# A change to a kernel

A Trainium2 kernel in raw Bass. Each change is traced through the code before it is run; then its result is given, and at the end why.

## The inputs

From the reference program:

~~~python
D_MODEL = 1024
BATCH = 1
SEQ = 512
DEPTH = 1
CHUNK = 64
A_HEADS = D_MODEL // 128
A_HEAD_DIM = 64
A_LEFT_CHUNKS = 8
A_BAND = A_LEFT_CHUNKS + 1
A_MAX_REL = 128
B_HEADS = D_MODEL // 128
B_Q_LORA = D_MODEL // 4
B_KV_LORA = D_MODEL // 8
B_NOPE = 64
B_ROPE = 32
B_V_DIM = 64
B_QK_DIM = B_NOPE + B_ROPE
ROPE_THETA = 10000.0
Q_BLOCK = 128
A_WIDTH = A_HEADS * A_HEAD_DIM
B_WIDTH = B_HEADS * B_V_DIM
D_MIX = A_WIDTH + B_WIDTH
IN_COLS = 3 * A_WIDTH + B_Q_LORA + B_KV_LORA + B_ROPE
D_FF = ((8 * D_MODEL // 3 + 127) // 128) * 128
EPS = 1e-6
NEG_INF = -1e30
CONV_WIDTH = D_MODEL // 2
RWKV_WIDTH = D_MODEL - CONV_WIDTH
RWKV_HEAD = 64
RWKV_HEADS = RWKV_WIDTH // RWKV_HEAD
CONV_K = 31
DECAY_LORA = 64
A_LORA = 64
GATE_LORA = 160
D_FF_2 = 2816
FFN_CONV_K = 3
N_RWKV_IN = 3 * RWKV_WIDTH + DECAY_LORA + A_LORA + GATE_LORA
N_IN = 2 * CONV_WIDTH + N_RWKV_IN
RMS_EPS = 1e-6
LN_EPS = 1e-5
LNX_EPS = 64e-5
_drawn_inputs = setup_inputs
def setup_inputs(seed=0):
    out = dict(first_inputs(seed))
    for name, value in second_inputs(seed + 1).items():
        if name != "x":
            out[name + "_2"] = value
    return out
def setup_inputs(seed=0):
    import zlib
    import numpy as np
    out = dict(_drawn_inputs(seed))
    spreads = {}
    factors = {'mix_norm': 4.59,
     'a_q_norm': 8.0,
     'a_k_norm': 8.0,
     'b_q_lat_norm': 8.0,
     'b_kv_lat_norm': 7.97,
     'b_q_nope_norm': 8.0,
     'b_q_rope_norm': 8.0,
     'b_k_nope_norm': 8.0,
     'b_k_rope_norm': 8.0,
     'ffn2_norm': 2.696,
     'mix_pre_g_2': 2.737,
     'mix_post_g_2': 3.769,
     'conv_dw_b_2': 7.093,
     'conv_ln_g_2': 15.96,
     'conv_ln_b_2': 37.096,
     'w2_2': 5.873,
     'k_k_2': 39.82,
     'k_a_2': 3.992,
     'lnx_g_2': 18.68,
     'lnx_b_2': 50.85,
     'ffn_pre_g_2': 2.869,
     'ffn_post_g_2': 4.144,
     'ffn_dw_b_2': 7.506}
    for name, (base, spread) in spreads.items():
        noise = np.random.default_rng([zlib.crc32(name.encode()), seed]).standard_normal(out[name].shape)
        drawn = base * np.exp(spread * noise) if base else spread * noise
        out[name] = __import__('jax').numpy.asarray(drawn.astype(out[name].dtype))
    for name, factor in factors.items():
        out[name] = (out[name] * factor).astype(out[name].dtype)
    return out
~~~

## The kernel

This version passes the check below. Parts that the changes do not touch are left out, as marked.

~~~python
from contextlib import ExitStack
import numpy as np
import concourse.bass as bass
from concourse import mybir
P = 128
T = 512
NT = T // P
D = 1024
KD = D // P
DFF = 2816
KF = DFF // P
CH = 64
NC = T // CH
RING = 4
SLAB = KD * P
# ... lines 16 to 18 left out
EPS = 1e-6
# ... lines 20 to 25 left out
SLABS = [("gu1", 2 * KF), ("down1", 24), ("in1", 16), ("uq", 2), ("ukv", 1), ("out1", 8),
         ("gu2", 2 * KF), ("down2", 24), ("in2", 23), ("out2", 8), ("up", 2 * KF), ("down3", 24)]
def starts(items):
    at, n = {}, 0
    for name, count in items:
        at[name] = n
        n += count
    return at, n
SLAB_AT, N_SLABS = starts(SLABS)
# ... lines 35 to 55 left out
RK_STEPS = ["tv", "tk tb tq", "ar+p0", "mr+mt", "q0", "q1 p1", "x", "p2+r1", "q2", "r2 q3", "r3", "rt1", "y1", "r4",
            "rt2", "y2", "r5", "w+z", "g+rho", "hd", "y", "d"]
def recurrence_plan():
    plan, made, unit = {}, 0, 0
    first = RK_STEPS.index("q0") + 1
    order = [(0, step) for step in RK_STEPS[:-1]] + [(1, step) for step in RK_STEPS[:first]] + [(0, RK_STEPS[-1])] + \
        [(1, step) for step in RK_STEPS[first:]]
    for half, step in order:
        for g in range(2):
            for item in step.split():
# ... lines 66 to 68 left out
                for i, name in enumerate(parts):
                    plan[half, name, g] = (made, unit % 6, i, len(parts))
                unit += len(parts)
    return plan
# ... lines 73 to 80 stand in the diff
    s = p[:, None] % CH
    c = {
# ... lines 83 to 100 left out
    rope = np.stack([np.cos(ang).T[j], np.sin(ang).T[j] * sign], 1).astype(np.float32)
    return (*tables, np.ascontiguousarray(rope))
def build(nc, x_in, slabs, ada_in, vec_in, both_in, block1_in, block2_in, rope_in, relb_in, lora_in, g2b_in,
          y_out):
    ctx = ExitStack()
    with ctx:
        base = -(-nc.sbuf_base // 64) * 64
        cursor = [base]
        def place(name, cols, dt=F32, offset=None):
            if offset is None:
                offset = cursor[0]
                cursor[0] += -(-4 * cols // 64) * 64
            return nc.alloc_sbuf_tensor_at(name, [P, cols], dt, offset=offset)
        def tiles(t, n, w=T):
            return t[:, 0:n * w].rearrange("p (n w) -> p n w", n=n)
        xT_t = place("xT", KD * T)
        h_at = cursor[0]
        hi_t, lo_t = place("h_hi", KD * T, F32R), place("h_lo", KD * T, F32R)
        w_at = cursor[0]
# ... lines 120 to 138 stand in the diff
            return tiles(place(name, n * w, dt, offset=arena + 4 * T * at), n, w)
        qa, ka, qn, kn = slot("qa", 0, 4), slot("ka", 4, 4), slot("qn", 8, 4), slot("kn", 12, 4)
        qr, kr, va = slot("qr", 16, 2), slot("kr", 18, 1), slot("va", 19, 4)
        cq, ckv = slot("cq", 23, 2), slot("ckv", 25, 1)
        cq_hi, cq_lo = slot("cq_hi", 26, 2, F32R), slot("cq_lo", 28, 2, F32R)
        ckv_hi, ckv_lo = slot("ckv_hi", 30, 1, F32R), slot("ckv_lo", 31, 1, F32R)
# ... lines 145 to 150 stand in the diff
        in_h = tiles(place("in_h", 2 * KD * T, offset=h_at), 2 * KD)
        conv_in, conv_out, conv_gate = tiles(arena_t, 4, T + 32), in_arena[:, 5:9, :], in_arena[:, 9:10, :]
# ... lines 153 to 176 left out
        bank = [bank_pair[i // 2][:, T * (i % 2):T * (i % 2) + T] for i in range(8)]
        def vec(k, j=0, n=1):
            return vec_t[:, VEC_AT[k] + j:VEC_AT[k] + j + n]
        def const(k):
            for t, at, cols in ((both_t, BOTH_AT, BOTH_COLS), (block1_t, BLOCK1_AT, BLOCK1_COLS),
                                (block2_t, BLOCK2_AT, BLOCK2_COLS)):
                if k in at:
                    return t[:, at[k]:at[k] + dict(cols)[k]]
# ... lines 185 to 187 left out
        gp = {"mixpost": mod_t[:, 64:72], "ffnpost": mod_t[:, 72:80]}
        shf = {"mixpre": mod_t[:, 0:8], "ffnpre": mod_t[:, 24:32]}
# ... lines 190 to 196 stand in the diff
        d_end, omka = [small_t[:, 28 + 16 * half:44 + 16 * half] for half in range(2)], small_t[:, 232:236]
        sems = {}
        def S(name):
            if name not in sems:
                sems[name] = ctx.enter_context(nc.semaphore(name))
            return sems[name]
# ... lines 203 to 215 left out
        def shift_rows(m):
            return slice(0, 32) if m == 2 else slice(0, P)
        def conv_slab(j):
            return 3 + 2 * j
# ... lines 220 to 225 stand in the diff
            if conv_slab(4) <= m < 23:
                return SLAB_AT["in2"] + mu_of(m - 8)
            return n
# ... lines 229 to 242 left out
        def tap_source(k, j):
            return conv_in[:, j, 2 + k:2 + k + T]
        def made_at(half, name, g):
            _, b, part, parts = RK_PLAN[half, name, g]
# ... lines 247 to 262 stand in the diff
            return t64.unsqueeze(1).to_broadcast([P, NC, CH])
        block = ctx.enter_context(nc.Block())
        @block.sync
        def _(sp):
            for dst, src in ((both_t, both_in), (vec_t, vec_in)):
                sp.dma_start(dst[:, :], src).then_inc(S("tables_in"), 16)
            for h in range(2):
                sp.dma_start(xT[:, 4 * h:4 * h + 4, :], x_in[:, 4 * h:4 * h + 4, :]).then_inc(S(f"x_in{h}"), 16)
                for r in (2 * h, 2 * h + 1):
# ... lines 272 to 278 stand in the diff
            for n in range(reordered * RING, after * RING):
                sp.wait_ge(S("slab_done"), n + 1 - RING)
                sp.dma_start(w_raw[:, n % RING, :], slabs[slab_source(n)]).then_inc(S(f"w_raw_in{n % RING}"), 16)
            with sp.Fori(after, N_LOADS // RING) as i:
                for r in range(RING):
                    sp.wait_ge(S("slab_done"), i * RING + (r + 1 - RING))
                    sp.dma_start(w_raw[:, r, :], slabs[i * RING + r]).then_inc(S(f"w_raw_in{r}"), 16)
# ... lines 286 to 290 left out
        def _(pool):
# ... lines 292 to 294 left out
                nc.gpsimd.tensor_scalar(w_hi[:, r, :], w_raw[:, r, :], 1.0, 1.0, ALU.mult, ALU.mult).then_inc(S("w_hi"), 1)
                pool.wait_ge(S("w_hi"), n + 1)
                nc.gpsimd.tensor_tensor(w_lo[:, r, :], w_raw[:, r, :], w_hi[:, r, :], ALU.subtract).then_inc(S("w_split"), 1)
            def normalise(t):
                _, _, L = pair_step(t)
# ... lines 300 to 302 left out
                    nc.gpsimd.tensor_scalar(p, p, of_step(row_sum, t)[:, e:e + 1], None, ALU.mult).then_inc(S("probs_normed"), 1)
            def add(name, src):
# ... lines 305 to 310 stand in the diff
                for r in range(RING):
# ... lines 312 to 320 stand in the diff
                split(n, n % RING, 16 * (n // RING + 1))
            added = (SLAB_AT["up"] + 3) // RING
# ... lines 323 to 334 left out
        def _(pe):
            mm = nc.tensor.matmul
            def passes(out, hi, lo, rhs_hi, rhs_lo, start, stop):
                mm(out, hi, rhs_hi, start=start, stop=False, skip_group_check=True)
                mm(out, hi, rhs_lo, start=False, stop=False, skip_group_check=True)
                return mm(out, lo, rhs_hi, start=False, stop=stop, skip_group_check=True)
            def product(out, n, r, act_h, act_l, ks=range(KD), first=0, start=True, stop=True, wait_k=None, at_slab=0):
                pe.wait_ge(S("w_split"), n + 1)
                for i, k in enumerate(ks):
                    if wait_k is not None:
                        wait_k(k)
                    w = slice(P * (at_slab + i), P * (at_slab + i) + P)
                    hi, lo = w_hi[:, r, w], w_lo[:, r, w]
                    a, b = start and i == 0, stop and i == len(ks) - 1
                    last = passes(out, hi, lo, act_h[:, first + k, :], act_l[:, first + k, :], a, b)
                return last
            def first_two(at, wait_k, wait_bank, late=None):
                for k in range(KD):
                    if late == "mix" and k == 5:
                        norm_stats(late)
                    for n in range(2):
                        if k == 0:
                            wait_bank(n)
                            pe.wait_ge(S("w_split"), at + n + 1)
                        if n == 0:
                            wait_k(k)
                        w, r = slice(P * k, P * k + P), (at + n) % RING
                        last = passes(bank[n], w_hi[:, r, w], w_lo[:, r, w], h_hi[:, k, :], h_lo[:, k, :], k == 0, k == KD - 1)
                        if k == KD - 1:
                            last.then_inc(S("slab_done"), 1)
                if late == "mix":
                    norm_spread(late)
                elif late:
                    norm_stats(late)
            def turned_passes(out, act_h, act_l, k, t, r, half, start, stop):
                tok, w = slice(P * t, P * t + P), slice(T * half, T * half + T)
                mm(out, act_h[:, k, tok], w_hi[:, r, w], start=start, stop=False, skip_group_check=True)
                mm(out, act_h[:, k, tok], w_lo[:, r, w], start=False, stop=False, skip_group_check=True)
                return mm(out, act_l[:, k, tok], w_hi[:, r, w], start=False, stop=stop, skip_group_check=True)
            def stat(out, square, mask, start, width):
                for t in range(NT):
                    last = mm(out[:, width * t:width * t + width], square[:, P * t:P * t + P], mask,
                              start=start and t == 0, stop=True, skip_group_check=True)
                return last
            def spread(out, cols, heads):
                w = P // heads
                for t in range(NT):
                    for e in range(heads):
                        c = cols[:, heads * t + e:heads * t + e + 1].to_broadcast([P, w])
                        if heads == 1:
                            last = nc.tensor.transpose(out[:, P * t:P * t + P], c, ident)
                        else:
                            last = mm(out[w * e:w * e + w, P * t:P * t + P], c, ident, start=True, stop=True,
                                      skip_group_check=True)
                return last
# ... lines 390 to 409 left out
            def after_norm(name):
                q = HI_AT[name]
                return lambda k: pe.wait_ge(S("norm_lo"), 8 * q + k + 1)
# ... lines 413 to 426 left out
            def down(name, o, done, done_at, norm):
# ... lines 428 to 443 left out
                if norm == "mixpre":
                    gained_stats()
                    pe.wait_ge(S("both_rs"), 1)
                    spread(bank[6], both_rs, 1).then_inc(S("both_spread"), 1)
                    pe.wait_ge(S("norm_rs"), NORMS.index(norm) + 1)
                    spread(bank[5], n_rs, 1).then_inc(S("norm_spread"), 1)
                else:
                    norm_spread(norm)
# ... lines 452 to 548 stand in the diff
            def scores(t):
                p, qb, L = pair_step(t)
# ... lines 551 to 558 stand in the diff
                    pe.wait_ge(S("row_nmax"), t - 1)
                if p < 4:
                    for e in range(2):
                        e64 = slice(CH * e, CH * e + CH)
                        mm(out[e][:, 0:L], qa[e64, p, qs], ka[e64, p, 0:L], start=True, stop=True).then_inc(S("scores"), 1)
# ... lines 564 to 568 left out
                for e in range(2):
                    at = 32 * ((2 * p + e) % 4)
                    e32 = slice(at, at + 32)
                    mm(out[e][:, 0:L], qr[e32, p // 2, qs], kr[e32, 0, 0:L], start=False, stop=True,
                       skip_group_check=True, tile_position=(at, 0)).then_inc(S("scores"), 1)
# ... lines 574 to 582 left out
            def values(t):
# ... lines 584 to 589 left out
                for kt in range(qb + 1):
                    for e in range(2):
                        h = 2 * (p % 4) + e
                        last = mm(bank[values_bank(p)][CH * e:CH * e + CH, P * qb:P * qb + P], v[:, kt, CH * h:CH * h + CH],
                                  probT[t % 2][:, e, P * kt:P * kt + P], start=qb == 0 and kt == 0, stop=kt == qb,
                                  skip_group_check=True)
                last.then_inc(S("values"), 1)
            scores(0)
            at = SLAB_AT["out1"]
            def out1_begun(m):
                pe.wait_ge(S("row_nmax"), 8 * NT - 1 + m // 2)
                if m == 0:
# ... lines 602 to 608 stand in the diff
                if 2 <= i < 8 * NT + 2:
# ... lines 610 to 614 left out
            for k in (6, 7):
                pe.wait_ge(S("o_lo"), k + 1)
                for m in range(3):
                    last = product(bank[m], at + m, (at + m) % RING, h_hi, h_lo, ks=(k,), start=False, stop=k == 7, at_slab=k)
# ... lines 619 to 912 left out
        def _(act):
# ... lines 914 to 987 left out
            act.wait_ge(S("rope_in"), 16)
            f(silc, silc, ACT.Silu).then_inc(S("silu_c"), 1)
            gate_up("gu1", 0)
            norm_squares("mix", xT, lambda j: act.wait_ge(S("x_new"), j + 1))
# ... lines 992 to 1021 stand in the diff
                if t >= 4:
                    act.wait_ge(S("probs_normed"), 2 * (t - 3))
                for e in range(2):
                    p = prob[:, 2 * (t % 4) + e, 0:L]
                    f(p, p, ACT.Exp, bias=of_step(row_nmax, t)[:, e:e + 1],
# ... lines 1027 to 1037 stand in the diff
            for i in range(8 * NT + 4):
                if 3 <= i < 8 * NT + 3:
# ... lines 1040 to 1042 left out
                if i < 8 * NT:
                    softmax(i)
                    p, qb, _ = pair_step(i)
# ... lines 1046 to 1067 left out
            def gate_in(j):
                act.wait_ge(S("slab_done"), SLAB_AT["in2"] + conv_slab(j) + 2)
# ... lines 1070 to 1072 left out
            def move(name, dst, g, half, scale=1.0):
                act.wait_ge(S("rk_mm"), RK_PLAN[half, name, g][0])
# ... lines 1075 to 1083 stand in the diff
                    G, i, b = LORA[n]
                    act.wait_ge(S("lora_mm"), n + 1)
                    if i < 2:
                        dst, bias = (rk_w, rk_a)[i][G // 2][:, G % 2, :], vec(("w0", "a0")[i], G)
                        f(dst, bank[b], ACT.Sigmoid, bias=bias).then_inc(S("lora_out"), 1)
# ... lines 1089 to 1211 left out
        def _(dve):
            v = nc.vector
            step = [0]
            def link(ins):
                step[0] += 1
                ins.then_inc(S("vector_step"), 1)
                dve.wait_ge(S("vector_step"), step[0])
# ... lines 1219 to 1335 left out
            for j in range(KD):
# ... lines 1337 to 1339 left out
                if j % 2:
                    n = j // 2
                    dve.wait_ge(S("w_hi"), n + 1)
                    v.tensor_tensor(w_lo[:, n, :], w_raw[:, n, :], w_hi[:, n, :], ALU.subtract).then_inc(S("w_split"), 1)
            for j in range(1, 7):
                sum_squares("ffn1", j)
            late_rs("ffn1", tmp[:, 0, :])
            dve.wait_ge(S("silu_c"), 1)
# ... lines 1348 to 1424 stand in the diff
                    dve.wait_ge(S("rope_in"), 32)
# ... lines 1426 to 1430 left out
            def score_max(t):
                p, _, L = pair_step(t)
                for e in range(2):
                    dve.wait_ge(S("scores"), 2 * t + e + 1)
                    b = 2 * (p % 2) + e
# ... lines 1436 to 1442 stand in the diff
                    last = v.tensor_tensor_reduce(out=prob[:, 2 * (t % 4) + e, 0:L], in0=bank[2 * (t % 2) + e][:, 0:L],
                                                  in1=added, scale=1.0, scalar=LOWEST, op0=ALU.add, op1=ALU.max,
# ... lines 1445 to 1450 left out
            def keep_turned(t):
                _, _, L = pair_step(t)
                dve.wait_ge(S("turned1"), t + 1)
                if t >= 2:
                    dve.wait_ge(S("values"), t - 1)
                v.tensor_copy(probT[t % 2][:, 1, 0:L], bank[5][:, 0:L]).then_inc(S("probT1"), 1)
            def out_lo(p):
                dve.wait_ge(S("o_hi"), p + 1)
                v.tensor_tensor(h_lo[:, p, :], bank[values_bank(p)][:, :], h_hi[:, p, :], ALU.subtract).then_inc(S("o_lo"), 1)
# ... lines 1460 to 1472 stand in the diff
                late_lo("ffn2", j)
# ... lines 1474 to 1483 left out
            def shifted(m):
                r, dst = shift_rows(m), shift_tile(m)
# ... lines 1486 to 1499 left out
            def prepare(half, g):
                G = 2 * half + g
# ... lines 1502 to 1519 left out
            def bonus(half, g):
                G = 2 * half + g
# ... lines 1522 to 1643 left out
            def out(half):
                r_, y_, d_ = of_half(rk_r, half), y_of[half], d_of[half]
                for g in range(2):
                    G = 2 * half + g
# ... lines 1648 to 1745 left out
    kr = win[:, 1920:1952]
    in1 = np.concatenate([win[:, 1536:1920], kr, kr, kr, kr, win[:, 0:1536]], 1)
    values = in1[:, 1536:].reshape(4, 2, P, T).transpose(0, 2, 1, 3).reshape(4, P, SLAB)
    uq = w["b_w_uq"].reshape(256, 8, 96)
    uq = np.concatenate([uq[:, :, :64].reshape(256, 512), uq[:, :, 64:].reshape(256, 256)], 1)
    uq = padded(_slabs(uq).reshape(2, 3, P, 2 * P).transpose(0, 2, 1, 3).reshape(2, P, 6 * P))
    ukv = w["b_w_ukv"].reshape(P, 8, 128)
    ukv = np.concatenate([ukv[:, :, :64].reshape(P, 512), ukv[:, :, 64:].reshape(P, 512)], 1)[None]
    w2 = w["w_in_2"]
    rw, zero = w2[:, 1024:], np.zeros((D, 96), np.float32)
    cols = [rw[:, 1536:1664], rw[:, 1664:1792], np.concatenate([rw[:, 1792:1824], zero], 1)]
# ... lines 1757 to 1765 left out
    slabs = np.concatenate([
        gate_up(w["ffn1_w_gate"], w["ffn1_w_up"]), down(w["ffn1_w_down"]), _slabs(in1[:, :1536]), values, uq, ukv, _slabs(w["w_out"]),
        gate_up(w["ffn2_w_gate"], w["ffn2_w_up"]), down(w["ffn2_w_down"]), _slabs(np.concatenate(cols, 1)),
        _slabs(w["w_out_2"]), gate_up(w["w_up_2"][:, :DFF], w["w_up_2"][:, DFF:]), down(w["w_down_2"]),
        np.zeros((N_LOADS - N_SLABS, P, SLAB), np.float32)])
# ... lines 1771 to 1792 left out
    both, block1, block2, rope = constants()
# ... lines 1794 to 1811 left out
~~~

## The check

Each version is built for the chip and then run in the instruction-level simulator with its race detector on. The run must end, and the outputs must be finite and agree with the reference within bounds. A version can fail by a data race, a semaphore race, a deadlock, NaN or inf, wrong values, a read of memory that it has not written, or a refusal by the build. The simulator fills memory that was never written with NaN and refuses most reads of bytes that still belong to an earlier tile. The race detector takes semaphore waits and drains, with what follows from them, as order. Queue order serves between TensorE's matmuls and transposes, except in the row-tile case below; on another engine it does not order a compute instruction's write after an earlier compute instruction's read, whatever the distance. It also counts as data races, when nothing orders them, two engines on one PSUM bank and 32-partition quadrant, reads included; two matmuls from different row tiles of one tiling mode into one bank and quadrant; and two Pool instructions in which different Q7 cores both read or both write the same 16 partitions, the cores being counted from each operand's start partition. A wait on an engine's compute instruction covers its earlier compute instructions. Most reads of SBUF or PSUM bytes last written under another tensor's name are refused, padding included.

## Change 1, to the kernel above

~~~diff
--- before.py
+++ after.py
@@ -73,8 +73,29 @@
 RK_PLAN = recurrence_plan()
 LORA = [(G, i, 4 + i) for G in range(4) for i in range(2)] + [(G, 2, 4 + n % 2) for n, G in enumerate((0, 1, 3, 2))]
 LORA_AT = {(G, i): n + 1 for n, (G, i, _) in enumerate(LORA)}
-IN1_RAW = ["cq0", "cq1", "ckv0", "kr0"] + [f"qa{j}" for j in range(4)] + [f"ka{j}" for j in range(4)]
-LATENT_RAW = ["qn0", "qn1", "qn2", "qn3", "qr0", "qr1", "kn0", "kn1", "kn2", "kn3"]
+IN1_ORDER = [0, 1, 2, 3, 4, 5, "uq0", 6, "uq1", 7, "ukv", 8, 9, 10, 11, 12, 13, 14, 15]
+IN1_POS = {unit: SLAB_AT["in1"] + i for i, unit in enumerate(IN1_ORDER)}
+IN1_FROM = [SLAB_AT["in1"] + u if isinstance(u, int) else SLAB_AT["uq"] + ("uq0", "uq1", "ukv").index(u) for u in IN1_ORDER]
+IN1_NAMES = ["cq0", "cq1", "ckv0", "kr0"] + [f"qa{j}" for j in range(4)] + [f"ka{j}" for j in range(4)]
+LATENTS = {"uq0": ["qn0", "qn1", "qn2"], "uq1": ["qn3", "qr0", "qr1"],
+           "ukv": ["kn0", "kn1", "kn2", "kn3", "vb0", "vb1", "vb2", "vb3"]}
+MADE, NORMED = {}, {}
+for _unit in IN1_ORDER[:15]:
+    for _name in LATENTS.get(_unit, [IN1_NAMES[_unit]] if isinstance(_unit, int) else []):
+        MADE[_name] = len(MADE)
+        if _name[:2] != "vb":
+            NORMED[_name] = len(NORMED)
+NORM_GROUP = {name: max(i - 1, 0) for name, i in NORMED.items()}
+N_HEAD_NORMS = len(NORMED) - 1
+def names_of(unit):
+    return LATENTS.get(unit, [IN1_NAMES[unit]] if unit in range(12) else [])
+SUMS_AFTER = {2: ["cq0", "cq1"], 3: ["ckv0"], 4: ["kr0"], 5: ["qa0"], "uq0": ["qa1"], 6: ["qn0", "qn1", "qn2"], "uq1": ["qa2"],
+              "kn3": ["qn3", "qr0", "qr1", "qa3"], 9: ["kn0", "kn1", "kn2", "kn3"], 12: ["ka0", "ka1", "ka2", "ka3"]}
+ROOTS_AFTER = {2: ["cq1"], 4: ["ckv0", "kr0"], "uq0": ["qa0", "qa1"], "uq1": ["qn0", "qn1", "qn2", "qa2"],
+               "ukv": SUMS_AFTER["kn3"], 9: SUMS_AFTER[9], 12: SUMS_AFTER[12]}
+APPLIED_AFTER = {3: ["cq0", "cq1"], 5: ["ckv0", "kr0"], 6: ["qa0", "qa1"], 7: ["qn0", "qn1", "qn2", "qa2"],
+                 8: SUMS_AFTER["kn3"], 10: SUMS_AFTER[9], 12: SUMS_AFTER[12]}
+LOWS_AFTER = {8: [], 9: ["ka0", "ka1"], 10: [], 11: ["ka3"], "kn": ["ka2"]}
 def constants():
     p = np.arange(P)
     t = np.arange(CH)
@@ -120,19 +141,25 @@
         wraw_t, whi_t = place("w_raw", RING * SLAB), place("w_hi", RING * SLAB, F32R)
         wlo_t = place("w_lo", RING * SLAB, F32R, offset=w_at)
         adaw_t, silc_t = place("adaw", 2 * SLAB), place("silc", SLAB)
+        tmp_at = cursor[0]
         tmp_t = place("tmp", 6 * T)
+        tmp_r = place("tmp_r", 6 * T, F32R, offset=tmp_at)
         vec_t, both_t = place("vec", N_VEC), place("both", N_BOTH)
         block_at = cursor[0]
         block2_t = place("block2", N_BLOCK2)
         block1_t = place("block1", N_BLOCK1, offset=block_at)
         mod_t, small_t = place("mod", 48 + 32), place("small", 256)
+        g2b_at = cursor[0]
         g2b_t = place("g2b", T)
+        masks_t = place("masks", 3 * P, F32R, offset=g2b_at)
+        ones_t = place("ones_of_masks", 3 * P, offset=g2b_at)
         arena = cursor[0]
         acth_t, actl_t = place("act_hi", KF * T, F32R), place("act_lo", KF * T, F32R)
         assert cursor[0] <= nc.sbuf_usable_end, (cursor[0], nc.sbuf_usable_end)
         xT, h_hi, h_lo = tiles(xT_t, KD), tiles(hi_t, KD), tiles(lo_t, KD)
         w_raw, w_hi, w_lo = (tiles(t, RING, SLAB) for t in (wraw_t, whi_t, wlo_t))
-        tmp = tiles(tmp_t, 6)
+        tmp, tmp_r = tiles(tmp_t, 6), tiles(tmp_r, 6)
+        masks = {n: masks_t[:, P * i:P * i + P] for i, n in enumerate((64, 32, 128))}
         act_hi, act_lo = tiles(acth_t, KF), tiles(actl_t, KF)
         def slot(name, at, n, dt=F32, w=T):
             assert at * T + n * w <= 2 * KF * T, name
@@ -145,6 +172,9 @@
         rope, vb, relb = tmp[:, 0:2, :], slot("vb", 34, 4), slot("relb", 40, 4)
         adaw, silc = tiles(adaw_t, 2, SLAB), silc_t[:, :]
         probT = slot("probT_even", 23, 2), slot("probT_odd", 38, 2)
+        hi_spare, rs_spare = slot("hi_spare", 38, 2, F32R), slot("rs_spare", 32, 1)
+        square_hi = [tmp_r[:, 4, :], tmp_r[:, 5, :], hi_spare[:, 0, :], hi_spare[:, 1, :]]
+        square_of = [(tmp[:, b, :], square_hi[b], tmp_r[:, b, :]) for b in range(4)]
         prob, maskb = slot("prob", 25, 8), slot("maskb", 33, 1)
         arena_t = place("in_arena", 2 * KF * T, offset=arena)
         in_arena = tiles(arena_t, 2 * KF)
@@ -190,7 +220,6 @@
         n_std, n_rs = small_t[:, 0:4], small_t[:, 4:8]
         both_ms, both_std, both_rs2, both_rs = (small_t[:, 8 + 4 * i:12 + 4 * i] for i in range(4))
         mod_sum = small_t[:, 236:237]
-        hd_rs = {"lat": small_t[:, 16:28], "main": small_t[:, 28:92], "up": small_t[:, 92:188]}
         gain_q = small_t[:, 200:203]
         row_max, row_nmax, row_sum = small_t[:, 238:246], small_t[:, 246:254], small_t[:, 188:196]
         keep_mu = small_t[:, 60:75]
@@ -220,6 +249,8 @@
         def mu_of(m):
             return m if m < 3 else m + (2, 2, -2, -2, 0, 0)[(m - 3) % 6]
         def slab_source(n):
+            if SLAB_AT["in1"] <= n < SLAB_AT["out1"]:
+                return IN1_FROM[n - SLAB_AT["in1"]]
             m = n - SLAB_AT["in2"]
             if 3 <= m < conv_slab(4):
                 return n + 12
@@ -247,16 +278,23 @@
             if parts == 1:
                 return bank[b].rearrange("p (c t) -> p c t", c=NC)
             return bank_pair[b // 2][:, :].rearrange("p (c n t) -> p c n t", c=NC, n=2)[:, :, part, :]
+        def head(name):
+            j = int(name[-1])
+            return {"cq": (cq, vec("b_q_lat_norm", j), 256), "ck": (ckv, vec("b_kv_lat_norm"), 128),
+                    "kr": (kr, vec("b_k_rope_norm"), 32), "qa": (qa, gain_q[:, 0:1], 64), "ka": (ka, vec("a_k_norm"), 64),
+                    "qn": (qn, gain_q[:, 1:2], 64), "qr": (qr, gain_q[:, 2:3], 32), "kn": (kn, vec("b_k_nope_norm"), 64),
+                    "vb": (vb, None, None)}[name[:2]]
+        def head_tile(name):
+            return head(name)[0][:, int(name[-1]), :]
+        def head_bank(name):
+            return bank[4 + NORM_GROUP[name] % 4]
         def pair_step(t):
             p, qb = divmod(t, NT)
             return p, qb, P * (qb + 1)
         def of_step(columns, t):
             return columns[:, 2 * (t % 4):2 * (t % 4) + 2]
-        late_steps = 12
         def values_bank(p):
             return 6 if p < 4 or p % 2 else 7
-        def spread_bank(r):
-            return 7 if r >= 11 else 6 if r % 2 == 0 else 4
         def rows(m, g=slice(None)):
             return m[:, g, :].rearrange("p (c t) -> p c t", c=NC)
         def every_chunk(t64):
@@ -272,7 +310,15 @@
                     sp.dma_start(w_raw[:, r, :], slabs[r]).then_inc(S(f"w_raw_in{r}"), 16)
             sp.dma_start(block1_t[:, :], block1_in).then_inc(S("block1_in"), 16)
             reordered, after = SLAB_AT["in2"] // RING, -(-SLAB_AT["out2"] // RING)
-            with sp.Fori(1, reordered) as i:
+            in1, out1 = SLAB_AT["in1"] // RING, -(-SLAB_AT["out1"] // RING)
+            with sp.Fori(1, in1) as i:
+                for r in range(RING):
+                    sp.wait_ge(S("slab_done"), i * RING + (r + 1 - RING))
+                    sp.dma_start(w_raw[:, r, :], slabs[i * RING + r]).then_inc(S(f"w_raw_in{r}"), 16)
+            for n in range(in1 * RING, out1 * RING):
+                sp.wait_ge(S("slab_done"), n + 1 - RING)
+                sp.dma_start(w_raw[:, n % RING, :], slabs[slab_source(n)]).then_inc(S(f"w_raw_in{n % RING}"), 16)
+            with sp.Fori(out1, reordered) as i:
                 for r in range(RING):
                     sp.wait_ge(S("slab_done"), i * RING + (r + 1 - RING))
                     sp.dma_start(w_raw[:, r, :], slabs[i * RING + r]).then_inc(S(f"w_raw_in{r}"), 16)
@@ -305,6 +351,13 @@
                 for j in range(1, KD, 2):
                     pool.wait_ge(S("norm_t"), 8 * SCALED_AT[name] + j + 1)
                     nc.gpsimd.tensor_tensor(xT[:, j, :], xT[:, j, :], src[:, j, :], ALU.add).then_inc(S("x_odd"), 1)
+            nc.gpsimd.memset(ones_t[:, 0:2 * P], 0.0).then_inc(S("masks_made"), 1)
+            nc.gpsimd.memset(ones_t[:, 2 * P:3 * P], 1.0).then_inc(S("masks_made"), 1)
+            pool.wait_ge(S("masks_made"), 2)
+            for i, w in enumerate((64, 32)):
+                for a in range(0, P, w):
+                    nc.gpsimd.memset(ones_t[a:a + w, P * i + a:P * i + a + w], 1.0).then_inc(S("masks_made"), 1)
+                    pool.wait_ge(S("masks_made"), 3 + 2 * i + a // w)
             pool.wait_ge(S("w_split"), RING)
             before = SLAB_AT["out1"] // RING
             with pool.Fori(1, before) as i:
@@ -312,9 +365,9 @@
                     split(i * RING + r, r, i * 16 + 16)
             for n in range(before * RING, SLAB_AT["out1"] + 3):
                 split(n, n % RING, 16 * (n // RING + 1))
-            nc.gpsimd.memset(maskb[:, 0, :], 0.0).then_inc(S("mask_made"), 1)
-            pool.wait_ge(S("mask_made"), 1)
-            nc.gpsimd.memset(maskb[0:CH, 0, T - CH:T], -1e30).then_inc(S("mask_made"), 1)
+            nc.gpsimd.memset(maskb[:, 0, :], 0.0).then_inc(S("masks_made"), 1)
+            pool.wait_ge(S("masks_made"), 9)
+            nc.gpsimd.memset(maskb[0:CH, 0, T - CH:T], -1e30).then_inc(S("masks_made"), 1)
             for t in range(8 * NT):
                 normalise(t)
             for n in range(SLAB_AT["out1"] + 3, (before + 2) * RING):
@@ -452,97 +505,61 @@
             pe.wait_ge(S("tables_in"), 32)
             gate_up("gu1", 0, "ffn1")
             down("down1", 0, "x_new", 0, "mix")
-            raw_n, spread_n = [0], [0]
-            def head_stat(name, bk, col, mask, width, start):
-                pe.wait_ge(S("hd_square"), raw_n[0] + 1)
-                if raw_n[0] == 0:
+            def head_stat(name):
+                i, g = NORMED[name], NORM_GROUP[name]
+                _, hi, lo = square_of[i % 4]
+                if i == 0:
+                    pe.wait_ge(S("masks_made"), 8)
                     pe.wait_ge(S("norm_std"), 2)
-                stat(bank[bk][:, col:col + NT * width], tmp[:, raw_n[0] % 2, :], const(mask)[:, 0:width], start, width)\
-                    .then_inc(S("hd_stat"), 1)
-                raw_n[0] += 1
-            def head_spread(cols, heads):
-                r = spread_n[0]
-                if r >= 2:
-                    pe.wait_ge(S("hd_applied"), r - 1 if r < 12 else r)
-                if r == 0:
                     pe.wait_ge(S("rs_copied"), 2)
-                spread(bank[spread_bank(r)], cols, heads).then_inc(S("hd_spread"), 1)
-                spread_n[0] += 1
-            at = SLAB_AT["in1"]
-            stats_in1 = [("cq0", 7, 0, "ones", 1, True), ("cq1", 7, 0, "ones", 1, False), ("ckv0", 7, 4, "ones", 1, False),
-                         ("kr0", 7, 8, "quarter", 1, False)] + \
-                        [(IN1_RAW[4 + j], 5, 8 * j, "head2", 2, j == 0) for j in range(8)]
-            pe.wait_ge(S("block1_in"), 16)
-            for m in range(16):
-                if m == 0:
-                    first_two(at, after_norm("mix"), lambda n: pe.wait_ge(S("x_new"), 5 + n), "mix")
-                elif 2 <= m < 12:
+                if g >= 4:
+                    pe.wait_ge(S("hd_applied"), g - 4 + 2)
+                pe.wait_ge(S("hd_lo"), i + 1)
+                width = head(name)[2]
+                mask = masks[min(width, P)]
+                mm(head_bank(name), mask, hi, start=name != "cq1", stop=False, skip_group_check=True)
+                mm(head_bank(name), mask, lo, start=False, stop=name != "cq0", skip_group_check=True).then_inc(S("hd_stat"), 1)
+            def latent(name, unit, i):
+                n = IN1_POS[unit]
+                r, out = n % RING, bank[MADE[name] % 4]
+                if i == 0:
+                    pe.wait_ge(S("w_split"), n + 1)
+                    pe.wait_ge(S("cq_split"), 3 if unit == "ukv" else 2)
+                pe.wait_ge(S("in1_raw"), MADE[name] - 3)
+                if name[:2] == "vb":
+                    last = turned_passes(out, ckv_hi, ckv_lo, 0, int(name[-1]), r, 1, True, True)
+                else:
+                    ks, a_hi, a_lo = (range(1), ckv_hi, ckv_lo) if unit == "ukv" else (range(2), cq_hi, cq_lo)
+                    for k in ks:
+                        w = slice(P * (len(ks) * i + k), P * (len(ks) * i + k) + P)
+                        last = passes(out, w_hi[:, r, w], w_lo[:, r, w], a_hi[:, k, :], a_lo[:, k, :], k == 0, k == len(ks) - 1)
+                last.then_inc(S("slab_done" if name == LATENTS[unit][-1] else "latent_mm"), 1)
+            first_two(SLAB_AT["in1"], after_norm("mix"), lambda n: pe.wait_ge(S("x_new"), 5 + n), "mix")
+            for unit in IN1_ORDER[2:]:
+                n = IN1_POS[unit]
+                if unit in LATENTS:
+                    for i, name in enumerate(LATENTS[unit]):
+                        latent(name, unit, i)
+                        if name == "kn3":
+                            for done in SUMS_AFTER["kn3"]:
+                                head_stat(done)
+                elif unit < 12:
+                    m = MADE[IN1_NAMES[unit]]
                     if m >= 4:
                         pe.wait_ge(S("in1_raw"), m - 3)
-                    product(bank[m % 4], at + m, (at + m) % RING, h_hi, h_lo).then_inc(S("slab_done"), 1)
-                elif m >= 12:
-                    pe.wait_ge(S("w_split"), at + m + 1)
-                    for k in (2 * (m - 12), 2 * (m - 12) + 1):
+                    product(bank[m % 4], n, n % RING, h_hi, h_lo).then_inc(S("slab_done"), 1)
+                else:
+                    pe.wait_ge(S("w_split"), n + 1)
+                    for k in (2 * (unit - 12), 2 * (unit - 12) + 1):
                         for t in range(NT):
                             if k == 0:
-                                pe.wait_ge(S("in1_raw"), 9 + t)
-                            last = turned_passes(bank[t], h_hi, h_lo, k, t, (at + m) % RING, k % 2, k == 0, k == KD - 1)
-                        for j in {2: (0,), 3: (1,), 4: (2,), 5: (3,), 6: (4, 5)}.get(k, ()):
-                            if j == 0:
-                                pe.wait_ge(S("hd_rs"), 2)
-                            head_spread(hd_rs["main"][:, 8 * j:8 * j + 8], 2)
+                                pe.wait_ge(S("in1_raw"), len(MADE) - 3 + t)
+                            last = turned_passes(bank[(t + 2) % 4], h_hi, h_lo, k, t, n % RING, k % 2, k == 0, k == KD - 1)
                     last.then_inc(S("slab_done"), 1)
-                if 1 <= m <= 12:
-                    head_stat(*stats_in1[m - 1])
-                if m == 6:
-                    pe.wait_ge(S("hd_rs"), 1)
-                    head_spread(hd_rs["lat"][:, 0:4], 1)
-                    head_spread(hd_rs["lat"][:, 4:8], 1)
-                if m == 7:
-                    head_spread(hd_rs["lat"][:, 8:12], 1)
-            for t in range(14):
-                if t < 6:
-                    n = SLAB_AT["uq"] + t // 3
-                    ks, first, a_hi, a_lo = range(2), 2 * (t % 3), cq_hi, cq_lo
-                else:
-                    n = SLAB_AT["ukv"]
-                    ks, first, a_hi, a_lo = range(1), t - 6, ckv_hi, ckv_lo
-                r = n % RING
-                if t in (0, 3, 6):
-                    pe.wait_ge(S("w_split"), n + 1)
-                if t == 0:
-                    pe.wait_ge(S("cq_split"), 2)
-                if t == 6:
-                    pe.wait_ge(S("cq_split"), 3)
-                pe.wait_ge(S("in1_raw"), 16 + t - 3)
-                for k in ks:
-                    w = slice(P * (first + k), P * (first + k) + P)
-                    if t < 10:
-                        last = passes(bank[t % 4], w_hi[:, r, w], w_lo[:, r, w], a_hi[:, k, :], a_lo[:, k, :],
-                                      k == 0, k == len(ks) - 1)
-                    else:
-                        last = turned_passes(bank[t % 4], a_hi, a_lo, 0, t - 10, r, 1, True, True)
-                last.then_inc(S("slab_done" if t in (2, 5, 13) else "latent_mm"), 1)
-                if t < 2:
-                    head_spread(hd_rs["main"][:, 48 + 8 * t:56 + 8 * t], 2)
-                if 2 <= t <= 11:
-                    i = t - 2
-                    if i < 4:
-                        spec = (i * 8, "head2", 2)
-                    elif i < 6:
-                        spec = (32 + 16 * (i - 4), "head4", 4)
-                    else:
-                        spec = (64 + 8 * (i - 6), "head2", 2)
-                    head_stat(LATENT_RAW[i], 7, *spec, i == 0)
+                for name in SUMS_AFTER.get(unit, []):
+                    head_stat(name)
             def late_norm(j):
-                if j < 10:
-                    if j == 0:
-                        pe.wait_ge(S("hd_rs"), 3)
-                    at, heads = (8 * j, 2) if j < 4 else (32 + 16 * (j - 4), 4) if j < 6 else (64 + 8 * (j - 6), 2)
-                    head_spread(hd_rs["up"][:, at:at + NT * heads], heads)
-                    return
                 m = (qr[:, 0, :], qr[:, 1, :], kr[:, 0, :])[j - 10]
-                pe.wait_ge(S("hd_applied"), 21)
                 if j > 10:
                     pe.wait_ge(S("roped"), j - 10)
                 mm(bank[7], const("swap"), m, start=True, stop=True).then_inc(S("swapped"), 1)
@@ -551,8 +568,10 @@
                 out = [bank[2 * (t % 2) + e] for e in range(2)]
                 qs = slice(P * qb, P * qb + P)
                 if t == 0:
-                    pe.wait_ge(S("hd_applied"), 11)
-                    pe.wait_ge(S("in1_raw"), 30)
+                    pe.wait_ge(S("hd_applied"), len(NORMED))
+                    pe.wait_ge(S("in1_raw"), len(MADE) + 2)
+                if t == 1:
+                    pe.wait_ge(S("in1_raw"), len(MADE) + 4)
                 if t == 4 * NT:
                     pe.wait_ge(S("roped"), 3)
                 if t >= 2:
@@ -602,7 +621,7 @@
                     pe.wait_ge(S("o_lo"), 6)
                 product(bank[m], at + m, (at + m) % RING, h_hi, h_lo, ks=range(6), stop=False)
             for i in range(8 * NT + 3):
-                if 1 <= i <= 13:
+                if 11 <= i <= 13:
                     late_norm(i - 1)
                 if i + 1 < 8 * NT:
                     scores(i + 1)
@@ -992,30 +1011,28 @@
             act.wait_ge(S("slab_done"), SLAB_AT["in1"])
             for h in range(4):
                 act.dma_start(relb[:, h, :], relb_in[h]).then_inc(S(f"relb_in{h // 2}"), 16)
-            raw = {"cq0": cq[:, 0, :], "cq1": cq[:, 1, :], "ckv0": ckv[:, 0, :], "kr0": kr[:, 0, :]}
-            for j in range(4):
-                raw |= {f"qa{j}": qa[:, j, :], f"ka{j}": ka[:, j, :], f"qn{j}": qn[:, j, :], f"kn{j}": kn[:, j, :]}
-            raw |= {"qr0": qr[:, 0, :], "qr1": qr[:, 1, :]}
-            for i, name in enumerate(IN1_RAW + LATENT_RAW):
-                act.wait_ge(S("in1_raw"), i + 1 if i < 12 else i + 5)
-                if i >= 2:
-                    act.wait_ge(S("hd_stat"), i - 1)
-                f(tmp[:, i % 2, :], raw[name], ACT.Square).then_inc(S("hd_square"), 1)
-                if i == 3:
-                    act.wait_ge(S("hd_stat"), 4)
-                    f(hd_rs["lat"][:, 0:4], bank[7][:, 0:4], ACT.Sqrt, bias=EPS, scale=1.0 / 256).then_inc(S("hd_std"), 1)
-                    f(hd_rs["lat"][:, 4:8], bank[7][:, 4:8], ACT.Sqrt, bias=EPS, scale=1.0 / 128).then_inc(S("hd_std"), 1)
-                    f(hd_rs["lat"][:, 8:12], bank[7][:, 8:12], ACT.Sqrt, bias=EPS, scale=1.0 / 32).then_inc(S("hd_std"), 1)
-                if i == 11:
-                    act.wait_ge(S("hd_stat"), 12)
-                    f(hd_rs["main"], bank[5][:, 0:64], ACT.Sqrt, bias=EPS, scale=1.0 / 64).then_inc(S("hd_std"), 1)
-                if i == 21:
-                    act.wait_ge(S("hd_stat"), 22)
-                    up = hd_rs["up"]
-                    f(up[:, 0:32], bank[7][:, 0:32], ACT.Sqrt, bias=EPS, scale=1.0 / 64).then_inc(S("hd_std"), 1)
-                    f(up[:, 32:64], bank[7][:, 32:64], ACT.Sqrt, bias=EPS, scale=1.0 / 32).then_inc(S("hd_std"), 1)
-                    f(up[:, 64:96], bank[7][:, 64:96], ACT.Sqrt, bias=EPS, scale=1.0 / 64).then_inc(S("hd_std"), 1)
-                    act.dma_start(rope, rope_in).then_inc(S("rope_in"), 16)
+            def head_square(name):
+                i = NORMED[name]
+                square, hi, _ = square_of[i % 4]
+                act.wait_ge(S("in1_raw"), MADE[name] + 1)
+                if i >= 4:
+                    act.wait_ge(S("hd_stat"), i - 3)
+                f(square, head_tile(name), ACT.Square).then_inc(S("hd_square"), 1)
+                act.wait_ge(S("hd_square"), i + 1)
+                f(hi, square, ACT.Copy).then_inc(S("hd_hi"), 1)
+            def head_roots(names):
+                for name in names:
+                    act.wait_ge(S("hd_stat"), NORMED[name] + 1)
+                    f(head_bank(name), head_bank(name), ACT.Ln, bias=EPS, scale=1.0 / head(name)[2]).then_inc(S("root_ln"), 1)
+                for name in names:
+                    act.wait_ge(S("root_ln"), NORM_GROUP[name] + 1)
+                    f(head_bank(name), head_bank(name), ACT.Exp, scale=-0.5).then_inc(S("hd_rs"), 1)
+            for unit in IN1_ORDER[:16]:
+                for name in names_of(unit):
+                    if name in NORMED:
+                        head_square(name)
+                head_roots(ROOTS_AFTER.get(unit, []))
+            act.dma_start(rope, rope_in).then_inc(S("rope_in"), 16)
             def softmax(t):
                 _, _, L = pair_step(t)
                 act.wait_ge(S("row_nmax"), t + 1)
@@ -1027,11 +1044,10 @@
                       accum_out=of_step(row_sum, t)[:, e:e + 1]).then_inc(S("probs"), 1)
             def keep_turned(t):
                 _, _, L = pair_step(t)
-                for e in range(2) if t < late_steps else range(1):
-                    act.wait_ge(S(f"turned{e}"), t + 1)
-                    if t >= 2:
-                        act.wait_ge(S("values"), t - 1)
-                    f(probT[t % 2][:, e, 0:L], bank[4 + e][:, 0:L], ACT.Copy).then_inc(S(f"probT{e}"), 1)
+                act.wait_ge(S("turned0"), t + 1)
+                if t >= 2:
+                    act.wait_ge(S("values"), t - 1)
+                f(probT[t % 2][:, 0, 0:L], bank[4][:, 0:L], ACT.Copy).then_inc(S("probT0"), 1)
             def out_hi(p):
                 act.wait_ge(S("values"), NT * p + NT)
                 f(h_hi[:, p, :], bank[values_bank(p)][:, :], ACT.Copy).then_inc(S("o_hi"), 1)
@@ -1075,9 +1091,9 @@
                 f(rows(dst, g), made_at(half, name, g), ACT.Copy, scale=scale).then_inc(S("rk_" + name), 1)
             def inverse_root(first, eps, scale, done):
                 for g in range(2):
-                    f(bank[6 + g][:, :], bank[6 + g][:, :], ACT.Ln, bias=eps, scale=scale).then_inc(S("rk_ln"), 1)
-                for g in range(2):
-                    act.wait_ge(S("rk_ln"), first + g + 1)
+                    f(bank[6 + g][:, :], bank[6 + g][:, :], ACT.Ln, bias=eps, scale=scale).then_inc(S("root_ln"), 1)
+                for g in range(2):
+                    act.wait_ge(S("root_ln"), N_HEAD_NORMS + first + g + 1)
                     f(bank[6 + g][:, :], bank[6 + g][:, :], ACT.Exp, scale=-0.5).then_inc(S(done), 1)
             def lora_outs(n0, n1):
                 for n in range(n0, n1):
@@ -1348,77 +1364,59 @@
             gate_up("gu1", 0)
             add_half(0, SLAB_AT["down1"], 3, 0.5, "mix")
             late_lo("mix", KD - 1)
-            rs_copy = vb[:, 0, :]
+            rs_copy = rs_spare[:, 0, :]
             late_rs("mix", rs_copy)
-            applied = [0]
-            def apply(dst, gain, scale=None):
-                r = applied[0]
-                dve.wait_ge(S("hd_spread"), r + 1)
-                ins = v.scalar_tensor_tensor(out=dst, in0=dst, scalar=gain, in1=bank[spread_bank(r)],
-                                             op0=ALU.mult, op1=ALU.mult)
-                applied[0] += 1
-                return ins
+            def head_raw(name, unit):
+                if unit not in LATENTS:
+                    dve.wait_ge(S("slab_done"), IN1_POS[unit] + 1)
+                    v.tensor_tensor(head_tile(name), bank[MADE[name] % 4], rs_copy, ALU.mult).then_inc(S("in1_raw"), 1)
+                    return
+                if name == LATENTS[unit][-1]:
+                    dve.wait_ge(S("slab_done"), IN1_POS[unit] + 1)
+                else:
+                    latents_before = sum(len(LATENTS[u]) - 1 for u in list(LATENTS)[:list(LATENTS).index(unit)])
+                    dve.wait_ge(S("latent_mm"), latents_before + LATENTS[unit].index(name) + 1)
+                v.tensor_copy(head_tile(name), bank[MADE[name] % 4]).then_inc(S("in1_raw"), 1)
+            def head_lo(name):
+                square, hi, lo = square_of[NORMED[name] % 4]
+                dve.wait_ge(S("hd_hi"), NORMED[name] + 1)
+                v.tensor_tensor(lo, square, hi, ALU.subtract).then_inc(S("hd_lo"), 1)
+            def head_apply(name):
+                dve.wait_ge(S("hd_rs"), NORM_GROUP[name] + 1)
+                t = head_tile(name)
+                v.scalar_tensor_tensor(out=t, in0=t, scalar=head(name)[1], in1=head_bank(name),
+                                       op0=ALU.mult, op1=ALU.mult).then_inc(S("hd_applied"), 1)
             def split_latent(src, hi, lo):
                 link(v.tensor_copy(hi, src))
                 v.tensor_tensor(lo, src, hi, ALU.subtract).then_inc(S("cq_split"), 1)
-            dest = [cq[:, 0, :], cq[:, 1, :], ckv[:, 0, :], kr[:, 0, :]] + [qa[:, j, :] for j in range(4)] + \
-                   [ka[:, j, :] for j in range(4)] + [va[:, t, :] for t in range(NT)]
             link(v.tensor_scalar(gain_q[:, 0:1], vec("a_q_norm"), 64.0 ** -0.5, None, ALU.mult))
             link(v.tensor_scalar(gain_q[:, 1:2], vec("b_q_nope_norm"), 96.0 ** -0.5, None, ALU.mult))
             link(v.tensor_scalar(gain_q[:, 2:3], vec("b_q_rope_norm"), 96.0 ** -0.5, None, ALU.mult))
-            for m in range(16):
-                if m == 12:
-                    dve.wait_ge(S("hd_std"), 4)
-                    v.reciprocal(hd_rs["main"], hd_rs["main"]).then_inc(S("hd_rs"), 1)
-                    for j in range(4):
-                        apply(qa[:, j, :], gain_q[:, 0:1]).then_inc(S("hd_applied"), 1)
-                    for j in range(2):
-                        apply(ka[:, j, :], vec("a_k_norm")).then_inc(S("hd_applied"), 1)
-                dve.wait_ge(S("slab_done"), SLAB_AT["in1"] + (m + 1 if m < 12 else 16))
-                if m < 12:
-                    v.tensor_tensor(dest[m], bank[m % 4], rs_copy, ALU.mult).then_inc(S("in1_raw"), 1)
-                else:
-                    v.tensor_scalar(dest[m], bank[m % 4], n_rs[:, m - 12:m - 11], None, ALU.mult).then_inc(S("in1_raw"), 1)
-                if m == 5:
-                    dve.wait_ge(S("hd_std"), 3)
-                    v.reciprocal(hd_rs["lat"], hd_rs["lat"]).then_inc(S("hd_rs"), 1)
-                if m == 6:
-                    dve.wait_ge(S("hd_spread"), 1)
-                    link(v.scalar_tensor_tensor(out=cq[:, 0, :], in0=cq[:, 0, :], scalar=vec("b_q_lat_norm", 0),
-                                                in1=bank[6][:, :], op0=ALU.mult, op1=ALU.mult))
-                    apply(cq[:, 1, :], vec("b_q_lat_norm", 1)).then_inc(S("hd_applied"), 1)
-                    dve.wait_ge(S("hd_applied"), 1)
+            for unit in IN1_ORDER[:16]:
+                names = names_of(unit)
+                for i, name in enumerate(names):
+                    head_raw(name, unit)
+                    if i >= 1 and names[i - 1] in NORMED:
+                        head_lo(names[i - 1])
+                for name in LOWS_AFTER.get(unit, names[-1:]):
+                    if name in NORMED:
+                        head_lo(name)
+                for name in APPLIED_AFTER.get(unit, []):
+                    head_apply(name)
+                if unit == 10:
+                    for name in LOWS_AFTER["kn"]:
+                        head_lo(name)
+                if unit == 3:
+                    dve.wait_ge(S("hd_applied"), 2)
                     for k in range(2):
                         split_latent(cq[:, k, :], cq_hi[:, k, :], cq_lo[:, k, :])
-                    apply(ckv[:, 0, :], vec("b_kv_lat_norm")).then_inc(S("hd_applied"), 1)
-                    dve.wait_ge(S("hd_applied"), 2)
+                if unit == 5:
+                    dve.wait_ge(S("hd_applied"), 3)
                     split_latent(ckv[:, 0, :], ckv_hi[:, 0, :], ckv_lo[:, 0, :])
-                if m == 8:
-                    apply(kr[:, 0, :], vec("b_k_rope_norm")).then_inc(S("hd_applied"), 1)
-            raw2 = [qn[:, j, :] for j in range(4)] + [qr[:, j, :] for j in range(2)] + [kn[:, j, :] for j in range(4)] + \
-                   [vb[:, t, :] for t in range(NT)]
-            latent_mm = 0
-            for t in range(14):
-                if t in (2, 5, 13):
-                    dve.wait_ge(S("slab_done"), SLAB_AT["uq"] + (2, 5, 13).index(t) + 1)
-                else:
-                    latent_mm += 1
-                    dve.wait_ge(S("latent_mm"), latent_mm)
-                v.tensor_copy(raw2[t], bank[t % 4][:, :]).then_inc(S("in1_raw"), 1)
-                if 1 <= t < 3:
-                    apply(ka[:, t + 1, :], vec("a_k_norm")).then_inc(S("hd_applied"), 1)
-            dve.wait_ge(S("hd_std"), 7)
-            v.reciprocal(hd_rs["up"], hd_rs["up"]).then_inc(S("hd_rs"), 1)
+            for t in (2, 3, 0, 1):
+                dve.wait_ge(S("slab_done"), SLAB_AT["out1"])
+                v.tensor_scalar(va[:, t, :], bank[(t + 2) % 4], n_rs[:, t:t + 1], None, ALU.mult).then_inc(S("in1_raw"), 1)
             def late_norm(j):
-                if j < 10:
-                    if j < 4:
-                        dst, gain = qn[:, j, :], gain_q[:, 1:2]
-                    elif j < 6:
-                        dst, gain = qr[:, j - 4, :], gain_q[:, 2:3]
-                    else:
-                        dst, gain = kn[:, j - 6, :], vec("b_k_nope_norm")
-                    apply(dst, gain).then_inc(S("hd_applied"), 1)
-                    return
                 k = j - 10
                 m = (qr[:, 0, :], qr[:, 1, :], kr[:, 0, :])[k]
                 if k == 0:
@@ -1436,7 +1434,7 @@
                     if p < 4 and t % NT == 0:
                         dve.wait_ge(S(f"relb_in{p % 2}"), 32 * (p // 2 + 1))
                     if t == 4 * NT:
-                        dve.wait_ge(S("mask_made"), 2)
+                        dve.wait_ge(S("masks_made"), 10)
                     if t >= 4:
                         dve.wait_ge(S(f"turned{e}"), t - 3)
                     added = relb[:, b, T - L:T] if p < 4 else maskb[:, 0, T - L:T]
@@ -1460,13 +1458,13 @@
             for i in range(8 * NT + 4):
                 if i < 8 * NT:
                     score_max(i)
-                if late_steps <= i - 3 < 8 * NT:
+                if 0 <= i - 3 < 8 * NT:
                     keep_turned(i - 3)
                 if i >= 4 and (i - 4) % NT == 3:
                     out_lo((i - 4) // NT)
                 if 1 <= i <= 8 * NT:
                     row_recip(i - 1)
-                if 1 <= i <= 13:
+                if 11 <= i <= 13:
                     late_norm(i - 1)
             add_half(8, SLAB_AT["out1"], 1, 1.0, "ffn2")
             for j in range(KD):
~~~

### Trace

1. Diff, in order.
- Tables: `IN1_ORDER` interleaves `uq0`, `uq1`, `ukv` with the sixteen in1 units. New `MADE`, `NORMED`, `NORM_GROUP` and the `*_AFTER` schedules.
- Placement: `tmp_r` aliases `tmp`; `masks_t` (F32R) and `ones_t` (F32) both sit at `g2b_at`; `hi_spare` is slots 38-39, `rs_spare` slot 32.
- `hd_rs` is removed, `slab_source` remapped, head helpers added, `spread_bank` and `late_steps` removed.
- SP: three load ranges before `reordered`.
- Pool: memsets into `ones_t`; `masks_made` replaces `mask_made`.
- PE: `head_stat` becomes an F32R mask product into banks 4 to 7; `wait_ge(S("block1_in"), 16)` goes away.
- ACT: square, hi copy, Ln and Exp in place; DVE: raw, lo, apply; `va` order 2, 3, 0, 1.
- Attention: ACT turns e=0 and DVE turns e=1 for every t; `inverse_root` uses `root_ln` with an offset.

2. Slab arithmetic. `gu1` 44 and `down1` 24 give in1 = 68; uq is 84, ukv 86, out1 87. SP loops cover 4..67, 68..87, then 88 up. `slab_source(68+6)` is 84 (uq0) and `slab_source(78)` is 86 (ukv). `slab_source(87)` falls through to 87. Ring waits are n-3 throughout. The loads match.

3. Numbering. `MADE`: cq0 0, cq1 1, ckv0 2, kr0 3, qa0 4, qa1 5, qn0-2 6-8, qa2 9, qn3 10, qr0-1 11-12, qa3 13, kn 14-17, vb 18-21, ka 22-25; length 26. `NORMED` has 22 entries, with ka at 18-21. Groups run 0..20, so `N_HEAD_NORMS` is 21, equal to the count of Ln instructions. The later `root_ln` offset agrees.

4. Could PE overwrite a sum bank still being read? `head_stat` for g >= 4 waits for `hd_applied` g-2. Group h finishes at application h+2, so g-4 finishes at g-2. Example: qn2, g=7, bank 7, waits for 5; qa0 (g=3) is the fifth application. Last: ka3, g=20, waits for 18, which is kn3. Ordered.

5. Do these waits form a cycle? First trips: DVE makes cq0 and cq1 raw, ACT squares and copies, DVE makes lows, PE sums after unit 2, ACT roots them, DVE applies at unit 3, and `cq_split` 2 opens uq0. Middle: PE after unit 6 needs application 5. DVE applies qa0 and qa1 after raw qa2, whose `slab_done` PE has already given; ACT's roots after uq0 need `hd_stat` 6, given after uq0. In ukv, kn0's square needs `hd_stat` 11, issued by PE after kn3, whose product needs only `in1_raw` 14. DVE holds kn0's low until after raw kn1, so it passes. Last: ka0's square needs `hd_stat` 15 after unit 9, where DVE takes ka0 and ka1 lows; PE's unit-9 product waits for `in1_raw` 20, already met. ka0-ka3 sums after unit 12 need `hd_lo` 22, reached at unit 11. No cycle.

6. Raw banks 0-3. For unit 12, `in1_raw` 23+t frees bank (t+2)%4: t=0 frees bank 2, ka0's. `scores(0)` uses banks 0 and 1 after count 28, when va t=2 and t=3 have been read; `scores(1)` waits for 30. Right. `latent_mm` has 2+2 before ukv, matching `latents_before`.

7. Square buffers. Index i reuses b=i%4 after `hd_stat` i-3, PE's sum i-4. The square is written and read as `tmp`; the low is written as `tmp_r` and read as `tmp_r`; hi is written and read under `tmp_r` or `hi_spare`. Names agree here. The rope DMA follows the wait for `hd_stat` 22, so tmp 0 and 1 are free.

8. `rs_spare` shares bytes with `prob` tile 7. Its last read is ka3's raw; the write of `prob` 7 is at t=3, after a `scores` wait that PE gave after `in1_raw` 28. This closes. `hi_spare` against `probT_odd` closes through `turned0` and `turned1`, after PE's sums.

9. The arithmetic of the masks: cq accumulates both tiles against all ones and divides by 256; ckv0 takes all ones too and divides by 128; 64- and 32-wide blocks fit the remaining heads. `start=name != "cq1"` preserves cq0's sum. Ln followed by Exp with -0.5 gives an inverse root. The values would be right.

10. Who writes the mask bytes? Pool writes only `nc.gpsimd.memset(ones_t...)`. Increments: two, then a=0,64 with waits 3 and 4, then a=0,32,64,96 with waits 5..8. Eight in all, each belonging to a memset of `ones_t`. PE waits `masks_made` 8 and passes `mask = masks[min(width, P)]`, a slice of `masks_t`. That is a different allocated tensor, name "masks", against "ones_of_masks".

11. Is there an unseen conversion into `masks_t`? The name is new in this diff, and appears only in its `place` and the `masks` dictionary; `masks` is read only by `head_stat`. An omitted unchanged line cannot write a name that did not exist. The alias `tmp_r` has a writer under its own name, and `w_lo` over `w_raw` likewise; `masks_t` has none. The first `head_stat` ("cq0", after unit 2) thus reads bytes last written under another tensor's name, which the stated check refuses. This is certain on every schedule.

12. The removed `block1_in` wait. `const("swap")` is read in `late_norm`, and the printed lines do not show which table holds it or whether another wait covers it. If it is in block1 and no other wait covers it, the PE read is unordered with that DMA. The g2b load is likewise unseen, so its order against the memsets stays open. Both are possible; the swap read comes later than the first head sum.

13. Weighing: the schedule, bank reuse and counts hold. The certain fault is the mask read in step 11, met at the first head sum. The possible data race over block1 ranks second, and a builder objection to F32 bytes feeding an F32R product third. The forecast is a refused read of memory not written under the name read.

Verdict before the run: it reads memory that it has not written, or goes out of bounds (chance of passing: 27 in 100).

### Result

The version read memory that it had not written, or went out of bounds.

~~~text
RuntimeError: Attempt to read data for sbuf tensor masks_66 (id: 23) accessed memory that's potentially conflicting with
  - ones_of_masks_67 (line 134, 
~~~

## Trying a fix

Steps 10 and 11 found this fault. The message's read tensor, masks_66 (id 23), is `masks_t`, and ones_of_masks_67, with its line 134, is `ones_t`; the text is cut there. One repair is to write the bytes as `masks_t`. Step 12's block1 wait is restored as a likely second need.

~~~diff
--- before.py
+++ after.py
@@ -359,4 +359,5 @@
                     nc.gpsimd.memset(ones_t[a:a + w, P * i + a:P * i + a + w], 1.0).then_inc(S("masks_made"), 1)
                     pool.wait_ge(S("masks_made"), 3 + 2 * i + a // w)
+            nc.gpsimd.tensor_scalar(masks_t[:, :], ones_t[:, :], 1.0, 1.0, ALU.mult, ALU.mult).then_inc(S("masks_made"), 1)
             pool.wait_ge(S("w_split"), RING)
             before = SLAB_AT["out1"] // RING
@@ -367,5 +368,5 @@
                 split(n, n % RING, 16 * (n // RING + 1))
             nc.gpsimd.memset(maskb[:, 0, :], 0.0).then_inc(S("masks_made"), 1)
-            pool.wait_ge(S("masks_made"), 9)
+            pool.wait_ge(S("masks_made"), 10)
             nc.gpsimd.memset(maskb[0:CH, 0, T - CH:T], -1e30).then_inc(S("masks_made"), 1)
             for t in range(8 * NT):
@@ -510,5 +511,5 @@
                 _, hi, lo = square_of[i % 4]
                 if i == 0:
-                    pe.wait_ge(S("masks_made"), 8)
+                    pe.wait_ge(S("masks_made"), 9)
                     pe.wait_ge(S("norm_std"), 2)
                     pe.wait_ge(S("rs_copied"), 2)
@@ -569,4 +570,5 @@
                 qs = slice(P * qb, P * qb + P)
                 if t == 0:
+                    pe.wait_ge(S("block1_in"), 16)
                     pe.wait_ge(S("hd_applied"), len(NORMED))
                     pe.wait_ge(S("in1_raw"), len(MADE) + 2)
@@ -1435,5 +1437,5 @@
                         dve.wait_ge(S(f"relb_in{p % 2}"), 32 * (p // 2 + 1))
                     if t == 4 * NT:
-                        dve.wait_ge(S("masks_made"), 10)
+                        dve.wait_ge(S("masks_made"), 11)
                     if t >= 4:
                         dve.wait_ge(S(f"turned{e}"), t - 3)
~~~

Eight memsets finish before Pool converts `ones_t` in place into `masks_t`, in the form `split` uses for `w_hi`. PE waits for count 9, and the two `maskb` memsets make 10 and 11, which Pool and DVE now await. The block1 wait before `scores(0)` cannot block, since SP issues that load early. The unseen g2b load may still overlap the masks, or a later fault may show; a pass is more likely than not. Chance of passing: 72 in 100.

The patched version passed the check.

The pass confirms that a write under the "masks" name ends the refusal; the patched version was not run on a chip. The conversion costs Pool one more instruction over the same 0.0 and 1.0. The wait on `block1_in` before `scores(0)` answers a guess at left-out lines and was not tested alone, so its need is unproven; it may be more order than the fault needs. The new sums, banks and schedule all stay.

## Why change 1 failed

The rule comes from the check's description: most reads of bytes last written under another tensor's name are refused, so equal addresses and a met `masks_made` wait do not help here. Before the change `stat` took its masks from `const(mask)`, table columns that DMAs such as `both_in` and `block1_in` write under the tables' own names. From the code, only the checker objects: 0.0 and 1.0 are the same bits in either view. The added conversion therefore quiets the check and leaves the values that the sums read the same.

The trace in hindsight. The forecast was right. Steps 10 and 11 decided it, and they hold. So do the recounts: eight `masks_made` increments before the first sum in the failing version, 26 entries in `MADE`, 22 in `NORMED`, 21 Ln instructions, and application 18 being kn3. Step 12 rested on left-out lines, and said so. The patched version keeps the placement at `g2b_at`, and no race over it was reported in the simulated check. It adds a block1 wait, so its pass does not settle whether the swap read needed one. Step 13's third doubt, a builder's objection to F32 bytes in an F32R product, did not come true: the failing version was stopped at a read, not by a refusal of the build.

To carry over. When a change places two tensors on overlapping bytes, whatever their dtypes, find for every read the last write of those bytes; for most reads, equal addresses and a satisfied semaphore do not meet this check unless that last write is under the name that is read.
